# A change to a kernel

A Trainium2 kernel in Tile for eight cores. Each change is traced through the code before it is run; then its result is given, and at the end why.

## The reference

~~~python
import math
import jax, jax.numpy as jnp
from jax import lax
import numpy as np
D_MODEL = 1024
BATCH = 1
SEQ = 1024
DEPTH = 1
CHUNK = 64
D_MIX = D_MODEL
SB_HEADS = 8
SB_HEAD_DIM = 64
D_SB = SB_HEADS * SB_HEAD_DIM
CONV_GROUPS = 8
D_CONV = D_MIX - D_SB
CONV_WIDTH = 3
Q_BLOCK = 128
D_IN_PROJ = 3 * D_SB + 3 * D_CONV
PEER_HEADS = 8
N_KEYS = 128
N_EXPERTS = N_KEYS * N_KEYS
D_KEY = 256
D_HALF = D_KEY // 2
TOPK_HALF = 16
TOPK = 16
TOKEN_BLOCK = 128
EPS = 1e-6
kernel_name = "hymba_stickbreak_shortconv_peer_block"
def _rmsnorm(x, g):
    x32 = x.astype(jnp.float32)
    inv = lax.rsqrt(jnp.mean(x32 * x32, axis=-1, keepdims=True) + EPS)
    return (x32 * inv).astype(x.dtype) * g
def _stick_breaking(q, k, v):
    seq = q.shape[2]
    scale = 1.0 / math.sqrt(q.shape[-1])
    outs = []
    for i in range(seq // Q_BLOCK):
        q0 = i * Q_BLOCK
        kv_len = q0 + Q_BLOCK
        qb = q[:, :, q0:kv_len].astype(jnp.float32)
        kb = k[:, :, :kv_len].astype(jnp.float32)
        vb = v[:, :, :kv_len]
        z = jnp.einsum('bhqd,bhkd->bhqk', qb, kb) * scale
        t_pos = q0 + jnp.arange(Q_BLOCK)
        s_pos = jnp.arange(kv_len)
        mask = s_pos[None, :] < t_pos[:, None]
        log_beta = jax.nn.log_sigmoid(z)
        log_1m = jnp.where(mask, jax.nn.log_sigmoid(-z), 0.0)
        log_stick = lax.cumsum(log_1m, axis=3, reverse=True) - log_1m
        a = jnp.where(mask, jnp.exp(log_beta + log_stick), 0.0)
        outs.append(jnp.einsum('bhqk,bhkd->bhqd', a.astype(vb.dtype), vb))
    return jnp.concatenate(outs, axis=2)
def _short_conv(xc, b_gate, c_gate, conv_w):
    seq = xc.shape[1]
    u = c_gate * xc
    up = jnp.pad(u, ((0, 0), (CONV_WIDTH - 1, 0), (0, 0)))
    y = sum(conv_w[w] * up[:, w:w + seq] for w in range(CONV_WIDTH))
    return b_gate * y
def _peer(h, w_q, sub_keys, expert_u, expert_v):
    bsz, seq, d = h.shape
    tok = h.reshape(bsz * seq, d)
    q = (tok @ w_q).reshape(-1, PEER_HEADS, D_KEY)
    q1, q2 = q[..., :D_HALF], q[..., D_HALF:]
    s1 = jnp.einsum('thd,kd->thk', q1, sub_keys[0]).astype(jnp.float32)
    s2 = jnp.einsum('thd,kd->thk', q2, sub_keys[1]).astype(jnp.float32)
    v1, i1 = lax.top_k(s1, TOPK_HALF)
    v2, i2 = lax.top_k(s2, TOPK_HALF)
    cand_s = (v1[..., :, None] + v2[..., None, :]).reshape(-1, PEER_HEADS, TOPK_HALF * TOPK_HALF)
    cand_i = (i1[..., :, None] * N_KEYS + i2[..., None, :]).reshape(-1, PEER_HEADS, TOPK_HALF * TOPK_HALF)
    top_s, pos = lax.top_k(cand_s, TOPK)
    idx = jnp.take_along_axis(cand_i, pos, axis=-1)
    gate = jax.nn.softmax(top_s, axis=-1).astype(h.dtype)
    n_blk = tok.shape[0] // TOKEN_BLOCK
    xb = tok.reshape(n_blk, TOKEN_BLOCK, d)
    ib = idx.reshape(n_blk, TOKEN_BLOCK, PEER_HEADS, TOPK)
    gb = gate.reshape(n_blk, TOKEN_BLOCK, PEER_HEADS, TOPK)
    def block_fn(args):
        xt, it, gt = args
        u = expert_u[it]
        vv = expert_v[it]
        act = jax.nn.gelu(jnp.einsum('thkd,td->thk', u, xt), approximate=False)
        return jnp.einsum('thk,thkd->td', gt * act, vv)
    out = lax.map(block_fn, (xb, ib, gb))
    return out.reshape(bsz, seq, d)
def setup_float32(seed: int = 0) -> dict:
    key = jax.random.key(0)
    ks = jax.random.split(key, 16)
    f32 = jnp.float32
    def gain(k, n):
        return (1.0 + 0.02 * jax.random.normal(k, (DEPTH, n))).astype(f32)
    return {
        "x": jax.random.normal(ks[0], (BATCH, SEQ, D_MODEL), f32),
        "norm1_g": gain(ks[1], D_MODEL),
        "w_in": jax.random.normal(ks[2], (DEPTH, D_MODEL, D_IN_PROJ), f32) * D_MODEL ** -0.5,
        "q_norm_g": gain(ks[3], SB_HEAD_DIM),
        "k_norm_g": gain(ks[4], SB_HEAD_DIM),
        "conv_w": jax.random.normal(ks[5], (DEPTH, CONV_WIDTH, D_CONV), f32) * CONV_WIDTH ** -0.5,
        "sb_out_g": gain(ks[6], D_SB),
        "conv_out_g": gain(ks[7], D_CONV),
        "w_out": jax.random.normal(ks[8], (DEPTH, D_MIX, D_MODEL), f32) * D_MIX ** -0.5,
        "norm2_g": gain(ks[9], D_MODEL),
        "peer_w_q": jax.random.normal(ks[10], (DEPTH, D_MODEL, PEER_HEADS * D_KEY), f32) * D_MODEL ** -0.5,
        "peer_sub_keys": jax.random.normal(ks[11], (DEPTH, 2, N_KEYS, D_HALF), f32) * D_HALF ** -0.5,
        "peer_u": jax.random.normal(ks[12], (DEPTH, N_EXPERTS, D_MODEL), f32) * D_MODEL ** -0.5,
        "peer_v": jax.random.normal(ks[13], (DEPTH, N_EXPERTS, D_MODEL), f32) * 0.5,
    }
def reference_float32(x, norm1_g, w_in, q_norm_g, k_norm_g, conv_w, sb_out_g, conv_out_g,
              w_out, norm2_g, peer_w_q, peer_sub_keys, peer_u, peer_v):
    bsz, seq, _ = x.shape
    for l in range(DEPTH):
        h = _rmsnorm(x, norm1_g[l])
        proj = h @ w_in[l]
        q, k, v, xc, b_gate, c_gate = jnp.split(
            proj, [D_SB, 2 * D_SB, 3 * D_SB, 3 * D_SB + D_CONV, 3 * D_SB + 2 * D_CONV], axis=-1)
        q = _rmsnorm(q.reshape(bsz, seq, SB_HEADS, SB_HEAD_DIM), q_norm_g[l]).transpose(0, 2, 1, 3)
        k = _rmsnorm(k.reshape(bsz, seq, SB_HEADS, SB_HEAD_DIM), k_norm_g[l]).transpose(0, 2, 1, 3)
        v = v.reshape(bsz, seq, SB_HEADS, SB_HEAD_DIM).transpose(0, 2, 1, 3)
        sb = _stick_breaking(q, k, v).transpose(0, 2, 1, 3).reshape(bsz, seq, D_SB)
        cv = _short_conv(xc, b_gate, c_gate, conv_w[l])
        mixed = jnp.concatenate([_rmsnorm(sb, sb_out_g[l]), _rmsnorm(cv, conv_out_g[l])], axis=-1)
        x = x + mixed @ w_out[l]
        h2 = _rmsnorm(x, norm2_g[l])
        x = x + _peer(h2, peer_w_q[l], peer_sub_keys[l], peer_u[l], peer_v[l])
    return x
_drawn_inputs = setup_float32
def setup_float32(seed=0):
    import zlib
    import numpy as np
    out = dict(_drawn_inputs(seed))
    spreads = {}
    factors = {'q_norm_g': 11.161,
     'k_norm_g': 15.521,
     'conv_out_g': 2.81,
     'sb_out_g': 5.178,
     'norm2_g': 3.55}
    for name, (base, spread) in spreads.items():
        noise = np.random.default_rng([zlib.crc32(name.encode()), seed]).standard_normal(out[name].shape)
        drawn = base * np.exp(spread * noise) if base else spread * noise
        out[name] = __import__('jax').numpy.asarray(drawn.astype(out[name].dtype))
    for name, factor in factors.items():
        out[name] = (out[name] * factor).astype(out[name].dtype)
    return out
def setup_inputs():
    return {k: jnp.asarray(v).astype(jnp.bfloat16) for k, v in setup_float32(0).items()}
def reference(**inputs):
    out = reference_float32(**{k: v.astype(jnp.float32) for k, v in inputs.items()})
    return jax.tree.map(lambda v: v.astype(jnp.bfloat16), out)
~~~

## The kernel

This version passes the check below. Lines that stand in the diff are not repeated here, as marked.

~~~python
from concourse import mybir, bass
AF = mybir.ActivationFunctionType
OP = mybir.AluOpType
AX = mybir.AxisListType
BF = mybir.dt.bfloat16
F16 = mybir.dt.float16
F32 = mybir.dt.float32
I32 = mybir.dt.int32
GROUPS = [list(range(8))]
EPS = 1e-6
KB = 1024
# ... lines 12 to 17 stand in the diff
def kernel(tc, ins, outs):
    nc = tc.nc
    pid = nc.sync.partition_id()
# ... lines 21 to 26 stand in the diff
    with big_cm as big, nrm_cm as nrm, ps_cm as psp:
        def bt(shape, dt, off, name):
            return big.tile(shape, dt, name=name, offset=off)
        turn = {}
# ... lines 31 to 96 stand in the diff
        segs = []
        off = 0
        for a in range(8):
            nb = 16 // (a + 1)
            segs.append((a, off, nb))
            nc.gpsimd.iota(iotc[:, off:off + nb], pattern=[[1, nb]], base=a * 16, channel_multiplier=0)
            off += nb
# ... lines 104 to 265 stand in the diff
            enc = bt([128, 4, 2, 128], I32, 146 * KB, "enc")
            cand = bt([128, 4, 50], F32, 150 * KB, "cand")
            ra = bt([128, 4, 16, 16], BF, 151 * KB, "ra")
            rb = bt([128, 4, 16, 16], F32, 153 * KB, "rb")
            tmp = bt([128, 2, 128], F32, 157 * KB, "tmp")
            for m in range(2):
                qp = ps(name="qp")
                for d in range(8):
                    nc.tensor.matmul(qp[:], wq[:, d, m * 128:(m + 1) * 128], h2T[h][:, :, d, :], start=(d == 0), stop=(d == 7))
                nc.scalar.copy(qT[:, m, :], qp[:])
            vv = nrm.tile([128, 4, 2, 16], F32, name="vv")
            for t in range(4):
                spx = ps([128, 2, 128], F32, "spx")
                for j in range(2):
                    nc.tensor.matmul(spx[:, j, :], qT[:, j, t * 128:(t + 1) * 128], kT[:, j, :], start=True, stop=True)
                nc.vector.scalar_tensor_tensor(enc[:, t], spx[:].bitcast(I32), -128,
                                               iot[:].unsqueeze(1).to_broadcast([128, 2, 128]),
                                               op0=OP.bitwise_and, op1=OP.bitwise_or)
                for j in range(2):
                    ev = enc[:, t, j, :].bitcast(F32)
                    nc.vector.max(vv[:, t, j, 0:8], ev)
                    nc.vector.match_replace(tmp[:, j, :], vv[:, t, j, 0:8], ev, -3.0e38)
                    nc.vector.max(vv[:, t, j, 8:16], tmp[:, j, :])
            ii = nrm.tile([128, 4, 2, 16], I32, name="ii")
            nc.vector.tensor_scalar(ii[:], vv[:].bitcast(I32), 127, None, op0=OP.bitwise_and)
            ib = nrm.tile([128, 4, 2, 16], BF, name="ib")
            nc.vector.tensor_copy(ib[:], ii[:])
            for a, o, nb in segs:
                nc.vector.tensor_tensor(cand[:, :, o:o + nb], vv[:, :, 0, a:a + 1].to_broadcast([128, 4, nb]),
                                        vv[:, :, 1, 0:nb], op=OP.add)
            nc.vector.tensor_tensor(cand[:, :, tail_off:tail_off + 8], vv[:, :, 0, 8:16],
                                    vv[:, :, 1, 0:1].to_broadcast([128, 4, 8]), op=OP.add)
            ci = cand[:].bitcast(I32)
            nc.vector.scalar_tensor_tensor(ci, ci, -256, iotc[:].unsqueeze(1).to_broadcast([128, 4, 50]),
                                           op0=OP.bitwise_and, op1=OP.bitwise_or)
            top = nrm.tile([128, 4, 16], F32, name="top")
            for t in range(4):
                nc.vector.max(top[:, t, 0:8], cand[:, t, :])
                nc.vector.match_replace(tmp[:, 0, 0:50], top[:, t, 0:8], cand[:, t, :], -3.0e38)
                nc.vector.max(top[:, t, 8:16], tmp[:, 0, 0:50])
            pk = nrm.tile([128, 3, 4, 16], F32, name="pk")
            pos = nrm.tile([128, 4, 16], I32, name="pos")
            posb = nrm.tile([128, 4, 16], BF, name="posb")
            for j in range(2):
                if j == 0:
                    nc.vector.tensor_scalar(pos[:], top[:].bitcast(I32), 240, 4, op0=OP.bitwise_and, op1=OP.logical_shift_right)
                else:
                    nc.vector.tensor_scalar(pos[:], top[:].bitcast(I32), 15, None, op0=OP.bitwise_and)
                nc.vector.tensor_copy(posb[:], pos[:])
                for t in range(4):
                    nc.vector.tensor_tensor(ra[:, t], posb[:, t].unsqueeze(1).to_broadcast([128, 16, 16]),
                                            iotm[:, 0:16, :], op=OP.is_equal)
                    nc.vector.tensor_tensor(rb[:, t], ra[:, t], ib[:, t, j, :].unsqueeze(2).to_broadcast([128, 16, 16]), op=OP.mult)
                    nc.vector.tensor_reduce(out=pk[:, j, t, :], in_=rb[:, t].rearrange("p a k -> p k a"), axis=AX.X, op=OP.add)
            ex = nrm.tile([128, 4, 16], F32, name="ex")
            sm = nrm.tile([128, 4], F32, name="sm")
            nc.vector.tensor_tensor(ex[:], top[:], top[:, :, 0:1].to_broadcast([128, 4, 16]), op=OP.subtract)
            nc.scalar.activation(ex[:], ex[:], AF.Exp)
            nc.vector.tensor_reduce(out=sm[:], in_=ex[:], axis=AX.X, op=OP.add)
            nc.vector.reciprocal(sm[:], sm[:])
            nc.vector.tensor_tensor(pk[:, 2], ex[:], sm[:].unsqueeze(2).to_broadcast([128, 4, 16]), op=OP.mult)
            pr = bt([16, 8, 3, TO], F32, 146 * KB, "prsend")
            for j in range(3):
                pp = ps([16, 512], F32, "pp")
                for t in range(4):
                    nc.tensor.transpose(pp[:, t * 128:(t + 1) * 128], pk[:, j, t, :], idf[:])
                nc.scalar.copy(pr[:, :, j, :], pp[:].rearrange("k (s t) -> k s t", s=8))
            po = nrm.tile([128, 3, TO], F32, name="po")
            bcast(po[:], pr[:], rearrange="R k S j t -> S (R k) j t")
            pb = nrm.tile([128, 3, TO], BF, name="pb")
            nc.vector.tensor_copy(pb[:], po[:])
            return pb
        Gr = [bt([128, 8, 16, TO], BF, (128 + 16 * h) * KB, f"Gr{h}") for h in range(NH)]
        def gates(h, pb):
            Gs = bt([128, 8, 16, TO], BF, 112 * KB, "Gs")
            gv = Gs[:].rearrange("p c i t -> p t (c i)")
            for c in range(TO // 16):
                ts = slice(c * 16, c * 16 + 16)
                A = bt([128, 128, 16], BF, (160 + 8 * (c % 2)) * KB, "ohA")
                B = bt([128, 128, 16], BF, (164 + 8 * (c % 2)) * KB, "ohB")
                nc.vector.tensor_tensor(A[:], iotm[:], pb[:, 0, ts].unsqueeze(1).to_broadcast([128, 128, 16]), op=OP.is_equal)
                nc.vector.tensor_tensor(B[:], iotm[:], pb[:, 1, ts].unsqueeze(1).to_broadcast([128, 128, 16]), op=OP.is_equal)
                nc.vector.tensor_tensor(B[:], B[:], pb[:, 2, ts].unsqueeze(1).to_broadcast([128, 128, 16]), op=OP.mult)
                for t4 in range(4):
                    g = ps([128, 4, 128], F32, "g")
                    for i in range(4):
                        t = t4 * 4 + i
# ... lines 353 to 407 stand in the diff
~~~

## The check

Each version is built for the chip and then run in the instruction-level simulator with its race detector on. The run must end, and the outputs must be finite and agree with the reference within bounds. A version can fail by a data race, a semaphore race, a deadlock, NaN or inf, wrong values, a read of memory that it has not written, or a refusal by the build. The simulator fills memory that was never written with NaN and refuses most reads of bytes that still belong to an earlier tile. Tile gives a tile its slot at its first write; tiles of one tag take their slots in the order in which the code first writes them, while other ready work may be reordered; a deadlock over slots is found when the kernel is built. The race detector takes semaphore waits and drains, with what follows from them, as order. Queue order serves between TensorE's matmuls and transposes, except in the row-tile case below; on another engine it does not order a compute instruction's write after an earlier compute instruction's read, whatever the distance. It also counts as data races, when nothing orders them, two engines on one PSUM bank and 32-partition quadrant, reads included; two matmuls from different row tiles of one tiling mode into one bank and quadrant; and two Pool instructions in which different Q7 cores both read or both write the same 16 partitions, the cores being counted from each operand's start partition. A wait on an engine's compute instruction covers its earlier compute instructions. Most reads of SBUF or PSUM bytes last written under another tensor's name are refused, padding included.

## Change 1, to the kernel above

~~~diff
--- before.py
+++ after.py
@@ -12,6 +12,7 @@
 NH = 2
 TH = 512
 TO = 64
+BIG = 1.0e30
 def input_shard_spec():
     cores = ("core_a", "core_b", "hbm")
     return {"peer_u": (None, cores, None), "peer_v": (None, cores, None)}
@@ -21,6 +22,7 @@
     pida = nc.scalar.partition_id()
     x = ins["x"][0]
     out = outs[0][0]
+    E = mybir.EngineType
     big_cm = tc.sbuf_pool(name="big", bufs=1)
     nrm_cm = tc.sbuf_pool(name="nrm", bufs=1)
     ps_cm = tc.psum_pool(name="ps", bufs=8)
@@ -31,66 +33,76 @@
         def rt(shape, dt, offs, name):
             turn[name] = turn.get(name, -1) + 1
             return bt(shape, dt, offs[turn[name] % len(offs)], name)
-        def ps(shape=(128, 512), dt=F32, name="b"):
-            return psp.tile(list(shape), dt, name=name, tag="b")
+        def ps(shape=(128, 512), dt=F32, name="b", tag="b"):
+            return psp.tile(list(shape), dt, name=name, tag=tag, bufs=3 if tag == "u" else 5)
         def bcast(dst, src, **kw):
             with tc.collective(replica_groups=GROUPS, shared_outs=[dst], sems=1) as cc:
                 (r,) = cc.sems
                 inc = cc.remote_dma_broadcast_einops(dst, src, remote_sem=r, **kw)
                 cc.wait_inc(r, inc, acquire=[dst])
-        xT = bt([128, 8, 1024], BF, 112 * KB, "xT")
+        def rsqrt(dst, src, scale, tmp):
+            t, a = tmp
+            nc.vector.tensor_scalar(t, src, scale, EPS, op0=OP.mult, op1=OP.add)
+            nc.vector.tensor_scalar(a.bitcast(I32), t.bitcast(I32), 1, None, op0=OP.logical_shift_right)
+            nc.vector.tensor_scalar(dst.bitcast(I32), a.bitcast(I32), -1.0, float(0x5F375A86), op0=OP.mult, op1=OP.add)
+            for _ in range(3):
+                nc.vector.tensor_tensor(a, dst, dst, op=OP.mult)
+                nc.vector.scalar_tensor_tensor(a, a, -0.5, t, op0=OP.mult, op1=OP.mult)
+                nc.vector.scalar_tensor_tensor(dst, a, 1.5, dst, op0=OP.add, op1=OP.mult)
+        g1t = nrm.tile([8, 128], BF, name="g1t")
+        nc.scalar.dma_start(out=g1t[:], in_=ins["norm1_g"][0].rearrange("(a p) -> a p", p=128))
+        xT = [bt([128, 1024], BF, (112 + 2 * d) * KB, f"xT{d}") for d in range(8)]
+        wraw = [bt([128, 2, 6, 64], BF, int(144 + 1.5 * d) * KB, f"wraw{d}") for d in range(0, 8, 2)]
+        wi = ins["w_in"][0].rearrange("(a p) (g c) -> p a g c", p=128, g=6)
         for d in range(8):
-            nc.sync.dma_start_transpose(out=xT[:, d, :], in_=x[:, d * 128:(d + 1) * 128])
-        gt = nrm.tile([20, 128], BF, name="gt")
+            nc.sync.dma_start_transpose(out=xT[d][:], in_=x[:, d * 128:(d + 1) * 128])
+            nc.scalar.dma_start(out=wraw[d // 2][:, d % 2], in_=wi[:, d, :, bass.ds(pida * 64, 64)])
+        gt = nrm.tile([28, 128], BF, name="gt")
         nc.gpsimd.memset(gt[:], 0.0)
-        nc.scalar.dma_start(out=gt[0:8, :], in_=ins["norm1_g"][0].rearrange("(a p) -> a p", p=128))
+        nc.scalar.dma_start(out=gt[0:8, :], in_=ins["norm2_g"][0].rearrange("(a p) -> a p", p=128))
         nc.scalar.dma_start(out=gt[8:16, 0:64], in_=ins["sb_out_g"][0].rearrange("(a p) -> a p", p=64))
         nc.scalar.dma_start(out=gt[8:16, 64:128], in_=ins["conv_out_g"][0].rearrange("(a p) -> a p", p=64))
         nc.scalar.dma_start(out=gt[16:17, 0:64], in_=ins["q_norm_g"][:, :])
         nc.scalar.dma_start(out=gt[16:17, 64:128], in_=ins["k_norm_g"][:, :])
         nc.scalar.dma_start(out=gt[17:20, 64:128], in_=ins["conv_w"][0][:, bass.ds(pida * 64, 64)])
-        wraw = bt([128, 8, 6, 64], BF, 128 * KB, "wraw")
-        wi = ins["w_in"][0].rearrange("(a p) (g c) -> p a g c", p=128, g=6)
-        for d in range(8):
-            nc.scalar.dma_start(out=wraw[:, d], in_=wi[:, d, :, bass.ds(pida * 64, 64)])
         kT = nrm.tile([128, 2, 128], BF, name="keysT")
         for j in range(2):
             nc.sync.dma_start_transpose(out=kT[:, j, :], in_=ins["peer_sub_keys"][0, j])
-        UT = bt([128, 8, 2048], BF, 0, "UT")
-        for d in range(8):
-            nc.sync.dma_start_transpose(out=UT[:, d, :], in_=ins["peer_u"][0][:, d * 128:(d + 1) * 128])
+        xoT = []
+        for h in range(NH):
+            t = bt([128, 8, TO], BF, (144 + h) * KB, f"xoT{h}")
+            for d in range(8):
+                nc.scalar.dma_start(out=t[:, d, :], in_=xT[d][:, bass.ds(pida * TO + h * TH, TO)])
+            xoT.append(t)
         wout = bt([128, 8, 1024], BF, 32 * KB, "wout")
         for half in range(2):
             nc.sync.dma_start(out=wout[half * 64:half * 64 + 64],
                               in_=ins["w_out"][0][half * 512:(half + 1) * 512, :].rearrange("(r p) d -> p r d", p=64))
-        g2b = bt([TO, 1024], BF, 152 * KB, "g2b")
-        nc.sync.dma_start(out=g2b[:], in_=ins["norm2_g"][0].partition_broadcast(TO))
-        xo = []
-        for h in range(NH):
-            t = bt([TO, 1024], BF, (140 + 2 * h) * KB, f"xo{h}")
-            nc.sync.dma_start(out=t[:], in_=x[bass.ds(pid * TO + h * TH, TO), :])
-            xo.append(t)
+        UT = [bt([128, 8, 1024], BF, 16 * KB * e, f"UT{e}") for e in range(2)]
+        def load_u(e):
+            for d in range(8):
+                nc.sync.dma_start_transpose(out=UT[e][:, d, :],
+                                            in_=ins["peer_u"][0][e * 1024:(e + 1) * 1024, d * 128:(d + 1) * 128])
+        load_u(0)
         wq = nrm.tile([128, 8, 256], BF, name="wq")
         nc.sync.dma_start(out=wq[:], in_=ins["peer_w_q"][0].rearrange("(a p) c -> p a c", p=128)[:, :, bass.ds(pid * 256, 256)])
         ones = nrm.tile([128, 128], BF, name="ones")
         nc.vector.memset(ones[:], 1.0)
-        zeros = nrm.tile([128, 128], BF, name="zeros")
-        nc.vector.memset(zeros[:], 0.0)
         blk = nrm.tile([128, 128], BF, name="blk")
         nc.vector.memset(blk[:], 0.0)
         nc.vector.memset(blk[0:64, 0:64], 1.0)
         nc.vector.memset(blk[64:128, 64:128], 1.0)
+        idb = nrm.tile([128, 128], BF, name="idb")
+        nc.gpsimd.affine_select(out=idb[:], in_=ones[:], pattern=[[1, 128]], base=0,
+                                channel_multiplier=-1, compare_op=OP.is_equal, fill=0.0)
         tri = nrm.tile([128, 128], BF, name="tri")
         nc.gpsimd.affine_select(out=tri[:], in_=ones[:], pattern=[[-1, 128]], base=0,
                                 channel_multiplier=1, compare_op=OP.is_gt, fill=0.0)
-        msk = nrm.tile([128, 128], BF, name="msk")
-        nc.gpsimd.affine_select(out=msk[:], in_=ones[:], pattern=[[1, 128]], base=0,
-                                channel_multiplier=-1, compare_op=OP.is_gt, fill=0.0)
-        idb = nrm.tile([128, 128], BF, name="idb")
-        nc.gpsimd.affine_select(out=idb[:], in_=ones[:], pattern=[[1, 128]], base=0,
-                                channel_multiplier=-1, compare_op=OP.is_equal, fill=0.0)
+        hid = nrm.tile([128, 128], BF, name="hid")
+        nc.gpsimd.tensor_tensor(hid[:], tri[:], idb[:], op=OP.add)
+        nc.gpsimd.tensor_scalar(hid[:], hid[:], BIG, None, op0=OP.mult)
         idf = nrm.tile([128, 128], F32, name="idf")
-        nc.vector.tensor_copy(idf[:], idb[:])
+        nc.gpsimd.tensor_copy(idf[:], idb[:])
         iot = nrm.tile([128, 128], I32, name="iot")
         nc.gpsimd.iota(iot[:], pattern=[[1, 128]], base=0, channel_multiplier=0)
         iotc = nrm.tile([128, 50], I32, name="iotc")
@@ -104,162 +116,181 @@
         nc.gpsimd.iota(iotc[:, off:off + 8], pattern=[[16, 8]], base=8 * 16, channel_multiplier=0)
         tail_off = off
         iotm = nrm.tile([128, 128, 16], BF, name="iotm")
-        nc.vector.tensor_copy(iotm[:], iot[:].unsqueeze(2).to_broadcast([128, 128, 16]))
-        sel = nrm.tile([128, 4, 64], BF, name="sel")
-        nc.vector.memset(sel[:], 0.0)
-        for m in range(4):
-            nc.vector.tensor_reduce(out=sel[:, m, 16 * m:16 * m + 16],
-                                    in_=idb[:].rearrange("p (r i) -> p i r", i=16), axis=AX.X, op=OP.max)
-        gp = ps([128, 20], BF, "gp")
-        nc.tensor.transpose(gp[:], gt[:], idb[0:20, 0:20])
-        gc = nrm.tile([128, 20], F32, name="gc")
+        nc.gpsimd.tensor_copy(iotm[:], iot[:].unsqueeze(2).to_broadcast([128, 128, 16]))
+        sel = nrm.tile([128, 4, 128], BF, name="sel")
+        nc.gpsimd.memset(sel[:], 0.0)
+        def fill_sel():
+            nc.vector.tensor_reduce(out=sel[:, 0, 0:16], in_=idb[:].rearrange("p (r i) -> p i r", i=16), axis=AX.X, op=OP.max)
+            for m in range(1, 4):
+                nc.vector.tensor_copy(sel[:, m, 32 * m:32 * m + 16], sel[:, 0, 0:16])
+        epsc = nrm.tile([128, 1], F32, name="epsc")
+        nc.vector.memset(epsc[:], EPS)
+        eps2 = nrm.tile([128, 1], F32, name="eps2")
+        nc.vector.memset(eps2[:], EPS * EPS)
+        g1p = ps([128, 8], BF, "g1p", "u")
+        nc.tensor.transpose(g1p[:], g1t[:], idb[0:8, 0:8])
+        g1c = nrm.tile([128, 8], F32, name="g1c")
+        nc.vector.tensor_copy(g1c[:], g1p[:])
+        N2 = [slice(0, 512), slice(512, 1024)]
+        pj = [[ps(name=f"pj{g}{n}", tag="b" if n == 0 else "u") for n in range(2)] for g in range(3)]
+        sx = [ps(name=f"sx{n}") for n in range(2)]
+        for d in range(8):
+            wg = rt([128, 384], F16, [156 * KB, 157 * KB, 158 * KB], "wg")
+            nc.vector.tensor_scalar(wg[:], wraw[d // 2][:, d % 2].rearrange("p g c -> p (g c)"), g1c[:, d:d + 1], None, op0=OP.mult)
+            sq = rt([128, 1024], BF, [160 * KB, 162 * KB, 164 * KB], "sqx")
+            nc.vector.tensor_tensor(sq[:], xT[d][:], xT[d][:], op=OP.mult)
+            for g in range(3):
+                for n in range(2):
+                    nc.tensor.matmul(pj[g][n][:], wg[:, g * 128:(g + 1) * 128], xT[d][:, N2[n]],
+                                     start=(d == 0), stop=(d == 7))
+            for n in range(2):
+                nc.tensor.matmul(sx[n][:], ones[:], sq[:, N2[n]], start=(d == 0), stop=(d == 7))
+        gp = ps([128, 28], BF, "gp")
+        nc.tensor.transpose(gp[:], gt[:], idb[0:28, 0:28])
+        gc = nrm.tile([128, 28], F32, name="gc")
         nc.vector.tensor_copy(gc[:], gp[:])
         gqk = nrm.tile([128, 1], F32, name="gqk")
         nc.vector.tensor_scalar(gqk[0:64], gc[0:64, 16:17], 0.125, None, op0=OP.mult)
-        nc.vector.tensor_copy(gqk[64:128], gc[64:128, 16:17])
-        wg = bt([128, 8, 384], F16, 134 * KB, "wg")
-        for d in range(8):
-            nc.vector.tensor_scalar(wg[:, d, :], wraw[:, d].rearrange("p g c -> p (g c)"), gc[:, d:d + 1], None, op0=OP.mult)
-        pj = [[ps(name=f"pj{g}{n}") for n in range(2)] for g in range(3)]
-        sx = [ps(name=f"sx{n}") for n in range(2)]
-        for d in range(8):
-            sq = rt([128, 1024], BF, [144 * KB, 146 * KB], "sqx")
-            nc.vector.tensor_tensor(sq[:], xT[:, d, :], xT[:, d, :], op=OP.mult)
-            for g in range(3):
-                for n in range(2):
-                    nc.tensor.matmul(pj[g][n][:], wg[:, d, g * 128:(g + 1) * 128], xT[:, d, n * 512:(n + 1) * 512],
-                                     start=(d == 0), stop=(d == 7))
-            for n in range(2):
-                nc.tensor.matmul(sx[n][:], ones[:], sq[:, n * 512:(n + 1) * 512], start=(d == 0), stop=(d == 7))
-        N2 = [slice(0, 512), slice(512, 1024)]
-        inv = bt([128, 1024], F32, 80 * KB, "inv")
-        inv2 = bt([128, 1024], F32, 84 * KB, "inv2")
-        e2 = bt([128, 1024], F32, 88 * KB, "e2")
-        tq = bt([128, 1024], F32, 92 * KB, "tq")
-        xcs = bt([128, 1024], F32, 96 * KB, "xcs")
-        uu = bt([128, 1024], F32, 100 * KB, "uu")
-        yy = bt([128, 1024], F32, 104 * KB, "yy")
-        bs = bt([128, 1024], F32, 108 * KB, "bs")
-        epsc = nrm.tile([128, 1], F32, name="epsc")
-        nc.vector.memset(epsc[:], EPS)
-        qkT = bt([64, 2, 1024], F16, 154 * KB, "qkT")
+        nc.vector.tensor_scalar(gqk[64:128], gc[64:128, 16:17], -1.0, None, op0=OP.mult)
+        qT, kN, vs, inv, mixed = [], [], [], [], []
+        H = slice(64, 128)
         for n in range(2):
-            s = N2[n]
-            sqk = rt([128, 512], BF, [148 * KB, 149 * KB], "sqk")
+            o4 = 48 * KB + 8 * KB * n
+            sqk = bt([128, 512], BF, (182 + n) * KB, f"sqk{n}")
             nc.scalar.activation(sqk[:], pj[0][n][:], AF.Square)
-            sk = ps(name="sk")
+            e2 = bt([128, 512], F32, o4, f"e2{n}")
+            nc.scalar.activation(e2[:], sx[n][:], AF.Identity, scale=EPS / 1024, bias=eps2[:])
+            iv = bt([128, 512], F32, o4 + 2 * KB, f"inv{n}")
+            nc.scalar.activation(iv[:], sx[n][:], AF.Sqrt, scale=1.0 / 1024, bias=epsc[:])
+            sk = ps(name="sk", tag="b")
             nc.tensor.matmul(sk[:], blk[:], sqk[:], start=True, stop=True)
-            nc.vector.tensor_scalar(e2[:, s], sx[n][:], EPS / 1024, EPS * EPS, op0=OP.mult, op1=OP.add)
-            nc.vector.scalar_tensor_tensor(tq[:, s], sk[:], 1.0 / 64, e2[:, s], op0=OP.mult, op1=OP.add)
-            nc.scalar.activation(tq[:, s], tq[:, s], AF.Ln)
-            nc.scalar.activation(tq[:, s], tq[:, s], AF.Exp, scale=-0.5)
-            nc.vector.scalar_tensor_tensor(qkT[:, 0, s], pj[0][n][0:64], gqk[0:64], tq[0:64, s], op0=OP.mult, op1=OP.mult)
-            nc.vector.scalar_tensor_tensor(qkT[:, 1, s], pj[0][n][64:128], gqk[64:128], tq[64:128, s], op0=OP.mult, op1=OP.mult)
-            nc.scalar.activation(inv[:, s], sx[n][:], AF.Ln, scale=1.0 / 1024, bias=epsc[:])
-            nc.scalar.activation(inv2[:, s], inv[:, s], AF.Exp, scale=-1.0)
-            nc.scalar.activation(inv[:, s], inv[:, s], AF.Exp, scale=-0.5)
-        vT = bt([64, 1024], BF, 150 * KB, "vT")
-        vs = nrm.tile([128, 8, 64], BF, name="vs")
-        for n in range(2):
-            nc.vector.tensor_tensor(vT[:, N2[n]], pj[1][n][0:64], inv[0:64, N2[n]], op=OP.mult)
-        vp = ps([128, 8, 64], BF, "vp")
-        for j in range(8):
-            nc.tensor.transpose(vp[:, j, :], vT[:, j * 128:(j + 1) * 128], idb[0:64, 0:64])
-        nc.vector.tensor_copy(vs[:], vp[:])
-        mixed = [nrm.tile([128, TH], BF, name=f"mixed{h}") for h in range(NH)]
-        def conv():
-            H = slice(64, 128)
-            for n in range(2):
-                s = N2[n]
-                nc.vector.tensor_tensor(xcs[H, s], pj[1][n][H], inv2[H, s], op=OP.mult)
-                nc.vector.tensor_tensor(uu[H, s], pj[2][n][H], xcs[H, s], op=OP.mult)
-                nc.vector.tensor_tensor(bs[H, s], pj[2][n][0:64], inv[0:64, s], op=OP.mult)
-            nc.vector.tensor_scalar(yy[H, :], uu[H, :], gc[H, 19:20], None, op0=OP.mult)
-            nc.vector.scalar_tensor_tensor(yy[H, 1:1024], uu[H, 0:1023], gc[H, 18:19], yy[H, 1:1024], op0=OP.mult, op1=OP.add)
-            nc.vector.scalar_tensor_tensor(yy[H, 2:1024], uu[H, 0:1022], gc[H, 17:18], yy[H, 2:1024], op0=OP.mult, op1=OP.add)
-            for h in range(NH):
-                nc.vector.tensor_tensor(mixed[h][H, :], yy[H, N2[h]], bs[H, N2[h]], op=OP.mult)
-        l2 = bt([128, 8, 512], F32, 160 * KB, "l2")
+            tq = bt([128, 512], F32, o4 + 4 * KB, f"tq{n}")
+            nc.vector.scalar_tensor_tensor(tq[:], sk[:], 1.0 / 64, e2[:], op0=OP.mult, op1=OP.add)
+            nc.scalar.activation(tq[:], tq[:], AF.Sqrt)
+            nc.vector.reciprocal(iv[:], iv[:])
+            nc.vector.reciprocal(tq[:], tq[:])
+            q = bt([64, 512], F16, (176 + n) * KB, f"qT{n}")
+            k = bt([64, 512], F16, (178 + n) * KB, f"kN{n}")
+            nc.vector.scalar_tensor_tensor(k[:], pj[0][n][64:128], gqk[64:128], tq[64:128], op0=OP.mult, op1=OP.mult)
+            nc.vector.scalar_tensor_tensor(q[:], pj[0][n][0:64], gqk[0:64], tq[0:64], op0=OP.mult, op1=OP.mult)
+            vT = bt([64, 512], BF, (180 + n) * KB, f"vT{n}")
+            nc.vector.tensor_tensor(vT[:], pj[1][n][0:64], iv[0:64], op=OP.mult)
+            vp = ps([128, 4, 64], BF, "vp")
+            for j in range(4):
+                nc.tensor.transpose(vp[:, j, :], vT[:, j * 128:(j + 1) * 128], idb[0:64, 0:64])
+            v = bt([128, 4, 64], BF, 116 * KB + 512 * n, f"vs{n}")
+            nc.scalar.copy(v[:], vp[:])
+            qT.append(q); kN.append(k); vs.append(v); inv.append(iv)
+            mixed.append(bt([128, TH], BF, (114 + n) * KB, f"mixed{n}"))
+        uu = [bt([128, 514], F32, 160 * KB + 2112 * n, f"uu{n}") for n in range(2)]
+        def conv(n):
+            o4 = 164 * KB + 512 + 4 * KB * n
+            xcs = bt([128, 512], F32, o4, f"xcs{n}")
+            bs = bt([128, 512], F32, o4 + 2 * KB, f"bs{n}")
+            u = uu[n]
+            nc.vector.tensor_tensor(xcs[H], pj[1][n][H], inv[n][H], op=OP.mult)
+            nc.vector.tensor_tensor(xcs[H], xcs[H], inv[n][H], op=OP.mult)
+            nc.vector.tensor_tensor(u[H, 2:514], pj[2][n][H], xcs[H], op=OP.mult)
+            nc.vector.tensor_tensor(bs[H], pj[2][n][0:64], inv[n][0:64], op=OP.mult)
+            if n == 0:
+                nc.gpsimd.memset(u[H, 0:2], 0.0)
+            else:
+                nc.gpsimd.tensor_copy(u[H, 0:2], uu[0][H, 512:514])
+            y = xcs
+            nc.gpsimd.tensor_scalar(y[H], u[H, 2:514], gc[H, 19:20], None, op0=OP.mult)
+            for w in (1, 0):
+                tp = bt([128, 512], F32, (150 + 2 * w) * KB, f"tap{n}{w}")
+                nc.gpsimd.tensor_scalar(tp[H], u[H, w:512 + w], gc[H, 17 + w:18 + w], None, op0=OP.mult)
+                nc.gpsimd.tensor_tensor(y[H], y[H], tp[H], op=OP.add)
+            nc.gpsimd.tensor_tensor(mixed[n][H, :], y[H], bs[H], op=OP.mult)
+        l2 = [bt([128, 512], F32, (96 + 2 * j) * KB, f"l2{j}") for j in range(8)]
         def attention(q):
             nj = 4 * q + 4
-            t1 = 512 * (q + 1)
             S = None
+            Cs = {}
             cols = {}
             for j in range(nj - 1, -1, -1):
-                lo = max(512 * q, 128 * j)
-                N = t1 - lo
-                c0 = lo - 512 * q
+                c0 = max(0, 128 * j - 512 * q)
+                N = 512 - c0
                 cols[j] = (c0, N)
-                z = ps(name="z")
-                nc.tensor.matmul(z[:, :N], qkT[:, 1, j * 128:(j + 1) * 128], qkT[:, 0, lo:t1], start=True, stop=True)
-                sp = rt([128, 512], BF, [80 * KB, 81 * KB, 82 * KB], "sp")
-                nc.scalar.activation(sp[:, c0:512], z[:, :N], AF.Softplus)
-                nc.scalar.activation(l2[:, j, c0:512], z[:, :N], AF.Softplus, scale=-1.0)
-                if j >= 4 * q:
-                    nc.vector.tensor_tensor(sp[:, c0:c0 + 128], sp[:, c0:c0 + 128], msk[:], op=OP.mult)
+                diag = j >= 4 * q
+                kj = kN[j // 4][:, (j % 4) * 128:(j % 4) * 128 + 128]
+                z = ps(name="z", tag="u" if q == 0 else "b")
+                nc.tensor.matmul(z[:, :N], kj, qT[q][:, c0:512], start=True, stop=not diag)
+                if diag:
+                    nc.tensor.matmul(z[:, 0:128], idb[:], hid[:], start=False, stop=True)
+                sp = rt([128, 512], F16, [128 * KB, 129 * KB, 130 * KB], "sp")
+                nc.scalar.activation(sp[:, c0:512], z[:, :N], AF.Softplus, scale=-1.0)
                 C = ps(name="C")
+                nc.scalar.activation(l2[j][:, :N], z[:, :N], AF.Softplus)
                 nc.tensor.matmul(C[:, :N], tri[:], sp[:, c0:512], start=True, stop=(S is None))
                 if S is not None:
                     nc.tensor.matmul(C[:, c0p - c0:N], ones[:], S[:, c0p:512], start=False, stop=True)
-                nc.vector.tensor_tensor(l2[:, j, c0:512], l2[:, j, c0:512], C[:, :N], op=OP.add)
+                nc.vector.tensor_tensor(l2[j][:, :N], l2[j][:, :N], C[:, :N], op=OP.add)
+                Cs[j] = l2[j][:, :N]
                 if j > 0:
+                    S2 = rt([128, 512], BF, [131 * KB, 132 * KB, 133 * KB], "S")
                     if S is None:
-                        S = sp
+                        nc.vector.tensor_copy(S2[:, c0:512], sp[:, c0:512])
                     else:
-                        S2 = rt([128, 512], BF, [83 * KB, 84 * KB, 85 * KB], "S")
                         if c0p > c0:
                             nc.vector.tensor_copy(S2[:, c0:c0p], sp[:, c0:c0p])
                         nc.vector.tensor_tensor(S2[:, c0p:512], sp[:, c0p:512], S[:, c0p:512], op=OP.add)
-                        S = S2
+                    S = S2
                     c0p = c0
-            o = ps(name="o")
-            nc.tensor.matmul(o[0:64, :], zeros[:, 0:64], vs[:].rearrange("p a b -> p (a b)"), start=True, stop=False)
-            for j in range(nj - 1, -1, -1):
+            o = ps(name="o", tag="u" if q == 0 else "b")
+            for j in range(nj):
                 c0, N = cols[j]
-                a = rt([128, 512], BF, [86 * KB, 87 * KB, 88 * KB], "a")
-                nc.scalar.activation(a[:, c0:512], l2[:, j, c0:512], AF.Exp, scale=-1.0)
-                if j >= 4 * q:
-                    nc.vector.tensor_tensor(a[:, c0:c0 + 128], a[:, c0:c0 + 128], msk[:], op=OP.mult)
-                nc.tensor.matmul(o[0:64, c0:512], vs[:, j, :], a[:, c0:512], start=False, stop=(j == 0))
+                a = rt([128, 512], BF, [134 * KB, 135 * KB, 136 * KB], "a")
+                nc.scalar.activation(a[:, c0:512], Cs[j], AF.Exp, scale=-1.0)
+                nc.tensor.matmul(o[0:64, c0:512], vs[j // 4][:, j % 4, :], a[:, c0:512], start=(j == 0), stop=(j == nj - 1))
             nc.vector.tensor_copy(mixed[q][0:64, :], o[0:64, :])
-        gout_done = []
         def scale_wout():
             for r in range(8):
-                nc.vector.tensor_scalar(wout[:, r, :].bitcast(F16), wout[:, r, :], gc[:, 8 + r:9 + r], None, op0=OP.mult) \
-                    if False else nc.vector.tensor_scalar(wout[:, r, :], wout[:, r, :], gc[:, 8 + r:9 + r], None, op0=OP.mult)
+                nc.gpsimd.tensor_scalar(wout[:, r, :], wout[:, r, :], gc[:, 8 + r:9 + r], None, op0=OP.mult)
         h2T = [bt([128, 8, 8, TO], BF, (64 + 8 * h) * KB, f"h2T{h}") for h in range(NH)]
-        x1 = [nrm.tile([TO, 1024], F32, name=f"x1_{h}") for h in range(NH)]
+        x1n = [bt([128, 1024], F32, (176 + 4 * h) * KB, f"x1n{h}") for h in range(NH)]
+        x1q = bt([128, 8, 4, 32], F32, 184 * KB, "x1p")
+        nc.gpsimd.memset(x1q[:], 0.0)
+        x1p = [x1q, x1q]
         def post(h):
-            mr = bt([128, 8, TO], BF, 96 * KB, "mr")
+            t = "u" if h == 0 else "b"
+            mr = bt([128, 8, TO], BF, 137 * KB, "mr")
             bcast(mr[:], mixed[h][:].rearrange("p (s t) -> p s t", s=8), rearrange="R p S t -> S p R t")
-            msq = bt([128, 8, TO], BF, 97 * KB, "msq")
+            msq = bt([128, 8, TO], BF, 138 * KB, "msq")
             nc.vector.tensor_tensor(msq[:], mr[:], mr[:], op=OP.mult)
-            mp = ps(name="mp")
+            mp = ps(name="mp", tag=t)
             for r in range(8):
                 nc.tensor.matmul(mp[:, :TO], blk[:], msq[:, r, :], start=(r == 0), stop=(r == 7))
-            im = nrm.tile([128, TO], F32, name="im")
-            nc.scalar.activation(im[:], mp[:, :TO], AF.Ln, scale=1.0 / 512, bias=epsc[:])
-            nc.scalar.activation(im[:], im[:], AF.Exp, scale=-0.5)
-            mn = bt([128, 8, TO], F16, 98 * KB, "mn")
-            nc.vector.tensor_tensor(mn[:], mr[:], im[:].unsqueeze(1).to_broadcast([128, 8, TO]), op=OP.mult)
-            xp = [ps(name=f"xp{n}") for n in range(2)]
-            for r in range(8):
-                for n in range(2):
-                    nc.tensor.matmul(xp[n][0:TO, :], mn[:, r, :], wout[:, r, N2[n]], start=(r == 0), stop=(r == 7))
+            im = nrm.tile([128, 3, TO], F32, name="im")
+            rsqrt(im[:, 0], mp[:, :TO], 1.0 / 512, (im[:, 1], im[:, 2]))
+            mn = bt([128, 8, TO], F16, 139 * KB, "mn")
+            nc.vector.tensor_tensor(mn[:], mr[:], im[:, 0].unsqueeze(1).to_broadcast([128, 8, TO]), op=OP.mult)
+            xp = ps([128, 8, TO], F32, name="xp", tag=t)
+            for d in range(8):
+                for r in range(8):
+                    nc.tensor.matmul(xp[:, d, :], wout[:, r, d * 128:(d + 1) * 128], mn[:, r, :], start=(r == 0), stop=(r == 7))
+            x1 = bt([128, 8, TO], F32, 140 * KB, "x1")
+            nc.vector.tensor_tensor(x1[:], xp[:], xoT[h][:], op=OP.add)
+            xs = bt([128, 8, TO], BF, 142 * KB, "xs")
+            nc.vector.tensor_tensor(xs[:], x1[:], x1[:], op=OP.mult)
+            np_ = ps(name="np", tag=t)
+            for d in range(8):
+                nc.tensor.matmul(np_[:, :TO], ones[:], xs[:, d, :], start=(d == 0), stop=(d == 7))
+            nc.gpsimd.tensor_copy(x1p[h][:, :, :, 0:16], x1[:].rearrange("p d (m i) -> p d m i", m=4))
+            iv2 = nrm.tile([128, 3, TO], F32, name="iv2")
+            rsqrt(iv2[:, 0], np_[:, :TO], 1.0 / 1024, (iv2[:, 1], iv2[:, 2]))
+            xg = bt([128, 8, TO], F32, 112 * KB, "xg")
+            nc.gpsimd.tensor_tensor(xg[:], x1[:], gc[:, 0:8].unsqueeze(2).to_broadcast([128, 8, TO]), op=OP.mult)
+            ho = bt([128, 8, TO], BF, 143 * KB, "ho")
+            nc.vector.tensor_tensor(ho[:], xg[:], iv2[:, 0].unsqueeze(1).to_broadcast([128, 8, TO]), op=OP.mult)
+            bcast(h2T[h][:], ho[:], repeat="R p a t -> S p R a t")
+        def x1_natural(h):
             for n in range(2):
-                nc.vector.tensor_tensor(x1[h][:, N2[n]], xp[n][0:TO, :], xo[h][:, N2[n]], op=OP.add)
-            h2 = bt([TO, 1024], BF, 100 * KB, "h2")
-            s2 = nrm.tile([TO, 1], F32, name="s2")
-            nc.scalar.activation(h2[:], x1[h][:], AF.Square, accum_out=s2[:])
-            nc.scalar.activation(s2[:], s2[:], AF.Ln, scale=1.0 / 1024, bias=epsc[0:TO])
-            nc.scalar.activation(s2[:], s2[:], AF.Exp, scale=-0.5)
-            nc.vector.scalar_tensor_tensor(h2[:], x1[h][:], s2[:], g2b[:], op0=OP.mult, op1=OP.mult)
-            hp = ps([128, 8, TO], BF, "hp")
-            for d in range(8):
-                nc.tensor.transpose(hp[:, d, :], h2[:, d * 128:(d + 1) * 128], idb[0:TO, 0:TO])
-            ho = bt([128, 8, TO], BF, 99 * KB, "ho")
-            nc.vector.tensor_copy(ho[:], hp[:])
-            bcast(h2T[h][:], ho[:], repeat="R p a t -> S p R a t")
+                xt = ps([128, 4, 128], F32, name="xt")
+                for d in range(4):
+                    nc.tensor.transpose(xt[:, d, :], x1p[h][:, n * 4 + d].rearrange("p m i -> p (m i)"), idf[:])
+                nc.scalar.copy(x1n[h][:, N2[n]], xt[:].rearrange("p a b -> p (a b)"))
         prs = [None] * NH
         def router(h):
             qT = bt([128, 2, 512], F16, 144 * KB, "qT")
@@ -353,55 +384,66 @@
                         nc.tensor.matmul(g[:, i, :], B[:, :, t], A[:, :, t], start=True, stop=True)
                     nc.scalar.copy(gv[:, c * 16 + t4 * 4:c * 16 + t4 * 4 + 4, :], g[:])
             bcast(Gr[h][:], Gs[:], rearrange="R p S i t -> S p R i t")
-        W = [bt([128, 16, TH], BF, (80 + 16 * h) * KB, f"W{h}") for h in range(NH)]
+        W = [[bt([128, TH], BF, (80 + 16 * h + i) * KB, f"W{h}_{i}") for i in range(16)] for h in range(NH)]
         def up(h):
             for i in range(16):
-                u = ps(name="u")
+                u = ps(name="u", tag="u")
                 for d in range(8):
-                    nc.tensor.matmul(u[:], UT[:, d, i * 128:(i + 1) * 128], h2T[h][:, :, d, :].rearrange("p r (m t) -> p m r t", t=16), start=(d == 0), stop=(d == 7))
-                nc.scalar.activation(W[h][:, i, :], u[:], AF.Gelu)
+                    nc.tensor.matmul(u[:], UT[i // 8][:, d, (i % 8) * 128:(i % 8 + 1) * 128],
+                                     h2T[h][:, :, d, :].rearrange("p r (m t) -> p m r t", t=16), start=(d == 0), stop=(d == 7))
+                nc.scalar.activation(W[h][i][:], u[:], AF.Gelu)
         def weigh(h):
             for i in range(16):
-                wv = W[h][:, i, :].rearrange("p (m r t) -> p m r t", m=4, r=8)
+                wv = W[h][i][:].rearrange("p (m r t) -> p m r t", m=4, r=8)
                 nc.vector.tensor_tensor(wv, wv, Gr[h][:, :, i, :].rearrange("p r (m t) -> p m r t", t=16), op=OP.mult)
         def down(h, V):
-            part = bt([128, 4, 1024], BF, 64 * KB, "part")
-            rcv = bt([128, 4, 1024], BF, 72 * KB, "rcv")
-            fin = bt([TO, 1024], BF, 160 * KB, "fin")
             for m in range(4):
-                yp = [ps(name=f"yp{n}") for n in range(2)]
-                for i in range(16):
-                    lw = W[h][:, i, m * 128:(m + 1) * 128]
-                    for n in range(2):
-                        nc.tensor.matmul(yp[n][:], lw, V[:, i, N2[n]], start=(i == 0), stop=(i == 15))
+                part = bt([128, 1024], BF, (64 + 2 * m) * KB, f"part{m}")
+                rcv = bt([128, 1024], BF, (72 + 2 * m) * KB, f"rcv{m}")
                 for n in range(2):
-                    nc.scalar.copy(part[:, m, N2[n]], yp[n][:])
-            bcast(rcv[:], part[:], rearrange="R (S i) m d -> S (R i) m d")
-            for n in range(2):
-                fp = ps(name="fp")
-                for m in range(4):
-                    nc.tensor.matmul(fp[0:TO, :], sel[:, m, :], rcv[:, m, N2[n]], start=(m == 0), stop=(m == 3))
-                nc.vector.tensor_tensor(fin[:, N2[n]], fp[0:TO, :], x1[h][:, N2[n]], op=OP.add)
-            fall = bt([TO, 8, 1024], BF, (112 if h == 0 else 128) * KB, f"fall{h}")
-            bcast(fall[:], fin[:], repeat="R p d -> S p R d")
-            nc.sync.dma_start(out=out[h * TH:(h + 1) * TH, :].rearrange("(r p) d -> p r d", p=TO), in_=fall[:])
-        conv()
+                    yp = ps(name=f"yp{n}", tag="u")
+                    for i in range(16):
+                        nc.tensor.matmul(yp[:], W[h][i][:, m * 128:(m + 1) * 128], V[i // 4][:, i % 4, N2[n]],
+                                         start=(i == 0), stop=(i == 15))
+                    if n == 0:
+                        nc.scalar.copy(part[:, N2[n]], yp[:])
+                    else:
+                        nc.vector.tensor_copy(part[:, N2[n]], yp[:])
+                bcast(rcv[:], part[:], rearrange="R (S i) d -> S (R i) d")
+                q = slice(32 * m, 32 * m + 16)
+                fin = bt([128, 1024], BF, (16 + 2 * (4 * h + m)) * KB, f"fin{h}{m}")
+                for n in range(2):
+                    fp = ps(name="fp")
+                    nc.tensor.matmul(fp[:], sel[:, m, :], rcv[:, N2[n]], start=True, stop=True)
+                    nc.vector.tensor_tensor(fin[q, N2[n]], fp[q, :], x1n[h][q, N2[n]], op=OP.add)
+                fall = bt([128, 8, 1024], BF, (112 if (m + h) % 2 == 0 else 0) * KB, f"fall{h}{m}")
+                bcast(fall[q], fin[q], repeat="R p d -> S p R d")
+                nc.sync.dma_start(out=out[h * TH:(h + 1) * TH, :].rearrange("(r k p) d -> p k r d", p=16, k=4)[:, m],
+                                  in_=fall[q])
+        with tc.manual_schedule(engines={E.Activation}):
+            attention(0)
+        conv(0)
         scale_wout()
-        attention(0)
         post(0)
-        attention(1)
+        x1_natural(0)
+        load_u(1)
+        conv(1)
+        with tc.manual_schedule(engines={E.Activation}):
+            attention(1)
         post(1)
+        x1_natural(1)
+        V = [bt([128, 4, 1024], BF, (32 + 8 * q) * KB, f"V{q}") for q in range(4)]
+        vsrc = ins["peer_v"][0].rearrange("(g p) d -> p g d", p=128)
+        for q in range(4):
+            nc.sync.dma_start(out=V[q][:], in_=vsrc[:, q * 4:q * 4 + 4])
+        fill_sel()
         pb0 = router(0)
         gates(0, pb0)
         up(0)
         pb1 = router(1)
         gates(1, pb1)
         up(1)
-        V = bt([128, 16, 1024], BF, 32 * KB, "V")
-        vsrc = ins["peer_v"][0].rearrange("(g p) d -> p g d", p=128)
-        for q in range(4):
-            nc.sync.dma_start(out=V[:, q * 4:q * 4 + 4], in_=vsrc[:, q * 4:q * 4 + 4])
         weigh(0)
+        weigh(1)
         down(0, V)
-        weigh(1)
         down(1, V)
~~~

### Trace

1. Hunks in order. Constants: `BIG`, `E`. PSUM: `ps` gets two tags, "b" with 5 slots and "u" with 3. Helper: `rsqrt` on VectorE. Loads: `xT`, `wraw`, `UT` split, `xoT` is cut from `xT`, norm2 goes into `gt`. Constants: `hid` replaces `msk`, `zeros` is dropped, `sel` widens to 128 columns. Projection: `wg` rotates, `pj` splits over the two tags. Norms: Sqrt and reciprocal, `k` negated. `conv(n)` moves mostly to Pool. Attention masks through PSUM. `post` works transposed, with `x1_natural`. `W`, `V`, `part`, `rcv`, `fin`, `fall` split. Call order changes, with `manual_schedule` on Activation.

2. PSUM count: 5 + 3 = 8 banks, the full memory. Tag u first holds `g1p`, then `pj01`, `pj11`, `pj21`. Tag b holds `pj00`, `pj10`, `pj20`, `sx0`, `sx1`, all five. Can `gp`, the sixth b tile, get a slot? `pj00` is released only after `q`, which needs `gqk`, `gc`, and so `gp`. But `sx0` is read only by the `e2` and `inv` activations, which need `eps2` and `epsc`, not `gc`. It frees, `gp` takes it, and `sk`, `vp` follow through that slot. No cycle with slots from the free pool.

3. Attention 0: u has `pj11` and `pj21` held until `conv(1)`, so one slot serves `z`, `o`, `mp`, `xp`, `np` in turn. Each `z` is read by two Softplus and then freed; `o` comes after the last `z`. Tag b has `pj10` and `pj20` held until `conv(0)`, three left for `C`. Nothing in `attention(0)` needs `conv(0)`. It closes, with one slot.

4. Fixed offsets. `xoT0` at 144 KiB covers `wraw0` (144 to 145.5). The `xoT` copies are coded before `wg` reads `wraw`. The first write must wait for the release of `wraw0`, after trip d=1. `wg` needs `wraw` and `g1c`, neither from `xoT`; no cycle. Later, `vs`, `mixed` and `xg` lie in the bytes of `xT`, after both the matmuls and the `xoT` copies.

5. `x1n0` at 176 to 180 KiB covers `qT0`, `qT1`, `kN0`, `kN1`. `x1_natural(0)` stands before `attention(1)`, which still reads `qT[1]` and both `kN`. So `nc.scalar.copy(x1n[h]...)` waits until the last `z` of `attention(1)`. Meanwhile two `xt` tiles hold two b slots. The b slots left are three, since `conv(0)` freed `pj10` and `pj20`; `z`, `C` and `o` of q=1 run in three. `x1q` is read by the transposes alone, so `post(1)` may rewrite it. The open point is whether `manual_schedule` keeps the earlier ACT copy ahead of the block. If only the block's own ACT order is fixed, the copy slides after it and no cycle exists.

6. Other extents: `uu0` 163840 to 165896, `uu1` 165952 to 168008, `xcs0` from 168448, last `bs1` ends at 176640, below `qT` at 180224. `tap` 150 to 154, `sp` 128 to 131, `S` to 134, `a` to 137, `mr` 137, `msq` 138, `mn` 139, `x1` 140 to 142, `xs` 142, `ho` 143. None overlaps a live neighbour.

7. Space. `big` ends at 188 KiB = 192512 bytes. `nrm`: `g1t`, `gt` 512; keys 512; `wq` 4096; five 256-byte masks 1280; `idf`, `iot` 1024; `iotc` 200; `iotm` 4096; `sel` 1024; small columns 156; `im`, `iv2` 1536; the router's tiles 4112. The sum is 18548, about 18700 padded. Together about 211200 against 212992, the roughly 208 KiB usable that the Trainium skill's SBUF page gives. It fits by under 2 KiB.

8. Mask: `tri + idb` is 1 where key p >= query c, the pairs the reference masks. With `k` negated, z = -s, and the mask adds 1e30. `sp` = softplus(-z) = softplus(s), 0 when masked; `l2` = softplus(z), 1e30 when masked, then Exp(-1e30) = 0. Does softplus overflow? Scores reach hundreds already with gains 11 and 15, where a plain exp would overflow fp32 in the passing version too; 1e30 itself stays finite in BF and F32. The products 0 * 1e30 are 0.

9. Accumulation: `z` opens with `start=True` over N columns, the mask matmul adds on columns 0:128, already written. `C` likewise. `o`: `for j in range(nj)` starts with j=0, c0=0, N=512, so the whole area is opened; later trips with c0 = 128, 256, 384 add. That replaces the zeros matmul. `xp` runs eight groups in one bank, each finished before the next `start`; a cleared bit on finished columns leaves their data, as the PSUM page of the Trainium skill states.

10. Are the K=64 and K=128 matmuls in `z` a row-tile clash? Both start at row 0 and are of different tile sizes, not different row tiles of one mode. Closed.

11. `rsqrt`: fp32 arithmetic on the int pattern loses low bits, up to some 64 units, harmless as a seed for three Newton steps: a = -0.5·y²·t, y = (a + 1.5)·y. One PSUM input, legal.

12. `conv`: `u` has two leading columns; w=2 uses `u[2:514]` with column 19, w=1 `u[1:513]` with 18, w=0 with 17. n=1 takes `uu0` 512:514. Pool touches no PSUM; all its operands in `conv` start at partition 64, so among these instructions no Q7 cores cross.

13. `post`: `xp[dim, d, tok]` matches `xoT`; `gc[:, 0:8]` now holds norm2, and `ho` keeps its layout for `h2T`.

14. Output: part rows are (r, t16), sent to S=r; `rcv` rows (R, i). `sel[:, m]` has columns 32m to 32m+15, so `fp[q]` sums for token 16m+i. `x1p` pads 16 to 32, hence `x1n` row 32m+i is the same token. The unwritten `fin` rows are never sent; `fall[q]` alone is read. `out` viewed "(r k p)" at k=m gives r·64 + 16m + p. Correct. `fall` alternates 112 and 0 KiB; h=0,m=3 and h=1,m=0 share 0 and wait by release. `fin` at 16 to 32 KiB takes `UT1` after `up(1)`, `V` takes `wout` and the `inv` area after `post(1)`.

15. `load_u(1)` transposes beside broadcasts; the Trainium skill warns of a hang for transposes with remote writes in flight. The tool serialises transposes against remote sends.

16. Weighing: no certain fault. The riskiest access is the copy into `x1n0` over `qT` and `kN`, closed by the release after `attention(1)`; a deadlock there is the main alternative. Forecast: a pass.

Verdict before the run: it passes the check (chance of passing: 67 in 100).

### Result

The version passed the check.

## Why change 1 passed

A near version produced NaN or inf:

~~~text
concourse.bass_interp.WorkerFailure: Worker process crashed during simulation: 1 (exit code 1), 2 (exit code 1), 3 (exit code 1), 4 (exit code 1), 5 (exit code 1), 6 (exit code 1), 7 (exit code 1), 8 (exit code 1)
Worker 1 raised bass_rust.NonfiniteError: xt_653 has 32768 nan elements, 50%
(The other workers' errors are in this exception's `raised`, and on stderr.)
~~~

From that version to this one:

~~~diff
--- before.py
+++ after.py
@@ -98,7 +98,8 @@
         tri = nrm.tile([128, 128], BF, name="tri")
         nc.gpsimd.affine_select(out=tri[:], in_=ones[:], pattern=[[-1, 128]], base=0,
-                                channel_multiplier=1, compare_op=OP.is_ge, fill=0.0)
+                                channel_multiplier=1, compare_op=OP.is_gt, fill=0.0)
         hid = nrm.tile([128, 128], BF, name="hid")
-        nc.gpsimd.tensor_scalar(hid[:], tri[:], BIG, None, op0=OP.mult)
+        nc.gpsimd.tensor_tensor(hid[:], tri[:], idb[:], op=OP.add)
+        nc.gpsimd.tensor_scalar(hid[:], hid[:], BIG, None, op0=OP.mult)
         idf = nrm.tile([128, 128], F32, name="idf")
         nc.gpsimd.tensor_copy(idf[:], idb[:])
@@ -222,15 +223,10 @@
                 nc.scalar.activation(sp[:, c0:512], z[:, :N], AF.Softplus, scale=-1.0)
                 C = ps(name="C")
-                nc.tensor.matmul(C[:, :N], kj, qT[q][:, c0:512], start=True, stop=False)
-                if diag:
-                    nc.tensor.matmul(C[:, 0:128], idb[:], hid[:], start=False, stop=False)
-                nc.tensor.matmul(C[:, :N], tri[:], sp[:, c0:512], start=False, stop=(S is None))
+                nc.scalar.activation(l2[j][:, :N], z[:, :N], AF.Softplus)
+                nc.tensor.matmul(C[:, :N], tri[:], sp[:, c0:512], start=True, stop=(S is None))
                 if S is not None:
                     nc.tensor.matmul(C[:, c0p - c0:N], ones[:], S[:, c0p:512], start=False, stop=True)
-                if q == 0:
-                    Cs[j] = C[:, :N]
-                else:
-                    nc.vector.tensor_copy(l2[j][:, :N], C[:, :N])
-                    Cs[j] = l2[j][:, :N]
+                nc.vector.tensor_tensor(l2[j][:, :N], l2[j][:, :N], C[:, :N], op=OP.add)
+                Cs[j] = l2[j][:, :N]
                 if j > 0:
                     S2 = rt([128, 512], BF, [131 * KB, 132 * KB, 133 * KB], "S")
@@ -255,5 +251,7 @@
         h2T = [bt([128, 8, 8, TO], BF, (64 + 8 * h) * KB, f"h2T{h}") for h in range(NH)]
         x1n = [bt([128, 1024], F32, (176 + 4 * h) * KB, f"x1n{h}") for h in range(NH)]
-        x1p = [bt([128, 8, 4, 32], F32, 184 * KB, f"x1p{h}") for h in range(NH)]
+        x1q = bt([128, 8, 4, 32], F32, 184 * KB, "x1p")
+        nc.gpsimd.memset(x1q[:], 0.0)
+        x1p = [x1q, x1q]
         def post(h):
             t = "u" if h == 0 else "b"
~~~

The place most easily broken is the padding of `x1p`. `post` writes only `x1p[h][:, :, :, 0:16]`, yet `x1_natural` transposes `x1p[h][:, n * 4 + d].rearrange("p m i -> p (m i)")`, all 4 × 32 columns of each d. Half of what the transposes read is therefore never produced by `post`.

`nc.gpsimd.memset(x1q[:], 0.0)` writes those columns before the first read. `x1p = [x1q, x1q]` makes both halves use that one tile, so the zeros survive `post(0)` and serve `post(1)`; no later line writes columns 16 to 32.

The near version made a separate tile per half, `f"x1p{h}"`, at one offset and with no memset. The simulator fills unwritten memory with NaN. The transpose turns each padding column into a row of `xt`: 16 of every 32 rows, 64 of 128, each with 4 × 128 elements, is 32768 of 65536. That is the message's `xt_653 has 32768 nan elements, 50%`.

The rule is the check's, shown by the message: memory that was never written is filled with NaN, and here the transposes carried it into `xt`. The padding rows of `x1n` are dropped in `down`, where only `fp[q, :]` and `x1n[h][q, ...]` are used, but the NaN is caught earlier, in `xt` itself.

On a chip. No chip run of this version is shown, and a pass in the simulator leaves that open.

The trace in hindsight. The deciding line was not traced: step 14 notes "x1p pads 16 to 32" but never asks who writes the padding, and step 5 discusses `x1q` only as a tile that `post(1)` may rewrite. No step, step 1 included, mentions the memset, so the pass was forecast without closing its main risk, and step 16 named another access as riskiest. Step 5 left open how `manual_schedule` places the earlier copy into `x1n0`, a guess about the builder; the pass shows that this build has no deadlock there. The recounted numbers of step 7 stand: 192512 and 18548 bytes against about 208 KiB. The masking of step 8 gave values within bounds.

To carry over. When a change pads a tile for alignment and a transpose reads the whole padded row, check that some line writes the padding under that tile's name, and that each reuse is the same tile and not a fresh one at the same offset whose padding no line writes.
